# A change to a kernel

A Trainium2 kernel in raw Bass. Each change is traced through the code before it is run; then its result is given, and at the end why.

## The inputs

From the reference program:

~~~python
D_MODEL = 1024
BATCH = 1
SEQ = 256
DEPTH = 2
F_WIDTH = D_MODEL
F_GROUP_DIM = 128
F_GROUPS = F_WIDTH // F_GROUP_DIM
RET_HEADS = 4
RET_DK = D_MODEL // RET_HEADS
RET_DV = D_MODEL // RET_HEADS
RET_QK = RET_HEADS * RET_DK
RET_V = RET_HEADS * RET_DV
CHUNK = 128
ROPE_BASE = 10000.0
DECAY_OFFSET_FWD = 0.0
DECAY_OFFSET_BWD = 0.5
D_FF = 2816
CONV_WIDTH = 3
N_MOD = 6
EPS = 1e-6
IN_SIZES = (F_WIDTH, RET_QK, RET_QK, RET_V, RET_V, D_MODEL, D_MODEL)
D_IN = F_WIDTH + 2 * RET_QK + 2 * RET_V + 2 * D_MODEL
GRID_W = 64
CTX_LEN = 256
POOL_WINDOWS = (2, 4, 8, 16)
POOL_GROUPS = 4
POOL_GROUP_DIM = D_MODEL // 16
POOL_WIDTH = POOL_GROUPS * POOL_GROUP_DIM
SGU_CHUNK = 128
SGU_HEADS = 4
SGU_HEAD_DIM = D_MODEL // 16
SGU_WIDTH = SGU_HEADS * SGU_HEAD_DIM
NA_HEAD_DIM = 64
NA_HEADS = D_MODEL // 128
NA_WIDTH = NA_HEADS * NA_HEAD_DIM
NA_KH = 8
NA_KW = 16
ROPE_THETA = 10000.0
N_BRANCH = 3
D_FF_2 = 4 * D_MODEL
P_END = POOL_WIDTH
U_END = P_END + SGU_WIDTH
def setup_inputs(seed=0):
    out = dict(first_inputs(seed))
    for name, value in second_inputs(seed + 1).items():
        if name != "x":
            out[name + "_2"] = value
    return out
def setup_inputs(seed=0):
    import zlib
    import numpy as np
    out = dict(_drawn_inputs(seed))
    spreads = {}
    factors = {'norm1_g': 7.263,
     'norm2_g': 5.8,
     'conv_b': 6.13,
     'final_g': 7.514,
     'ctx_2': 21.432,
     'pool_scale_2': 2.693,
     'na_rpb_2': 61.472,
     'c_ctx_2': 8.0,
     'norm1_g_2': 3.673,
     'norm2_g_2': 4.448,
     'sgu_b_2': 5.993}
    for name, (base, spread) in spreads.items():
        noise = np.random.default_rng([zlib.crc32(name.encode()), seed]).standard_normal(out[name].shape)
        drawn = base * np.exp(spread * noise) if base else spread * noise
        out[name] = jnp.asarray(drawn.astype(out[name].dtype))
    for name, factor in factors.items():
        out[name] = (out[name] * factor).astype(out[name].dtype)
    return out
~~~

## The kernel

This version passes the check below. Parts that the changes do not touch are left out, as marked.

~~~python
from contextlib import ExitStack
import numpy as np
import concourse.bass as bass
from concourse import mybir
F32 = mybir.dt.float32
F32R = mybir.dt.float32r
ALU = mybir.AluOpType
ACT = mybir.ActivationFunctionType
AX_X = mybir.AxisListType.X
P = 128
D = 1024
DC = D // P
# ... lines 13 to 29 left out
PAIRS = HEADS2 // 2
BEHIND_SCORES = [["gp0"], ["gs0"], ["gp1"], ["gs1", "so1"]]
BEHIND_TRANSPOSES = [["po0"], ["so0"], ["po1"], ["ga0"]]
def layer_steps(layer):
    if layer < 2:
# ... lines 35 to 41 left out
        s += [("wo", 8, 8), ("n2", 0, 1)]
# ... lines 43 to 61 left out
    s += [("wo0", 4, 4), ("wo1", 4, 4), ("n2", 0, 1)] if ctx else [("wo", 8, 8), ("n2", 0, 1)]
# ... lines 63 to 86 left out
class Plan:
    def __init__(self):
# ... lines 89 to 91 left out
        for layer, name, units, groups in steps:
# ... lines 93 to 96 left out
        self.index, self.free_at = [], []
        unit = partial = group = 0
        for layer, name, units, groups in steps:
            self.step[layer, name] = (unit, units, group, groups)
            for i in range(units):
                if (layer, name) == (0, "in") and i % 4 == 0:
                    self.stream += [("mod", 0, q + i // 2) for q in (0, 1, DC, DC + 1)]
                if unit + i in self.ahead:
                    self.stream.append(("mod",) + self.ahead[unit + i])
                self.index.append(len(self.stream))
# ... lines 107 to 121 left out
    def schedule(self, first):
        self.ahead = {}
        behind_norm = {first[key] + NR - i for key in first if key[1] in ("in", "up0", "pu", "f0") for i in (1, 2)}
        at = 0
        for layer, name, offset, rate, blocks in SCHEDULE:
            at = max(at, first[layer, name] + offset)
            for n, (target, j) in enumerate(blocks):
                while any(at + rate * part in behind_norm for part in range(4)):
                    at += 1
                for part in range(4):
                    self.ahead[at + rate * part] = (target, 4 * j + part)
                end = at + 3 * rate
                at += 4 * rate
                need = (first[target, "n1"] if j < 4 else first[target, "n2"] if j < 10 else first[target, "dn0" if target < 2 else "d00"])
# ... lines 136 to 138 left out
PLAN = Plan()
# ... lines 140 to 146 left out
    for layer in range(4):
# ... lines 148 to 150 left out
    for layer in range(2):
        add(f"convw_{layer}", 3 * 2 * FC)
        add(f"convb_{layer}", 2 * FC)
    for layer in range(2, 4):
# ... lines 155 to 159 left out
def program(nc, t):
    with ExitStack() as ctx:
# ... lines 162 to 177 left out
        idle = sb("idle", [1, 16])
# ... lines 179 to 192 left out
        ones = sb("ones", [P, P])
# ... lines 194 to 272 left out
        s = {n: sem(n) for n in (
            "loaded", "idle", "y_added", "x_loaded", "ctx_loaded", "c_in", "early", "x_rest", "dftg_in", "rope1_in", "dfts_in", "decay_in", "loaded2", "small2", "bias_in",
# ... lines 275 to 287 left out
        def grp(layer, name, i=0, at=None):
# ... lines 289 to 293 left out
        def _(sp):
# ... lines 295 to 298 left out
            for n in range(NS):
                sp.dma_start(stage[:, n, :], t["stream"][n]).then_inc(arrived[n], 16)
                if n == 0:
                    sp.dma_start(cols[:, 0:EARLY], t["cols"][:, 0:EARLY]).then_inc(s["early"], 16)
# ... lines 303 to 313 left out
            cut = (PLAN.index[PLAN.step[2, "pu"][0]] - NS) // NS
# ... lines 315 to 342 left out
            cut2 = PLAN.index[PLAN.step[2, "f0"][0]] // NS
# ... lines 344 to 357 left out
        def _(pe):
# ... lines 359 to 369 left out
            def unit_ready(m):
                pe.wait_ge(unit_done, done_value(PLAN.index[m]))
# ... lines 372 to 386 left out
            def feature_block(layer, name, xh, xl, T, x_ready, k0=0, before=None,
                              after_norm=None):
                m0, nu, g0, ng = PLAN.step[layer, name]
                constant_products(layer, name)
                for i in range(nu):
# ... lines 392 to 400 left out
                    for n in range(ng):
# ... lines 402 to 404 left out
                        for k in range(KC):
                            c = k0 + KC * i + k
                            w = slice(k * COLS + n * P, k * COLS + (n + 1) * P)
                            first, final = i == 0 and k == 0, i == nu - 1 and k == KC - 1
# ... lines 409 to 411 left out
                        if i == nu - 1:
                            close_group(last, g0 + n)
                    if i < nu - 1:
                        last.then_inc(units_used, 1)
            def split_units(layer, name, xh, xl, whole, hooks):
                m0, nu, g0, ng = PLAN.step[layer, name]
                assert nu - whole <= NR
                def part(i, v, n):
# ... lines 420 to 423 left out
                    for k in range(KC):
# ... lines 425 to 429 left out
                        last = mm(out, w_lo[:, slot, w], xh[:, c, tok], start=False, stop=i == nu - 1 and k == KC - 1,
                                  skip_group_check=True)
                    if i == nu - 1 and n % 2:
# ... lines 433 to 440 left out
                for v in range(2):
                    for i in range(whole, nu):
# ... lines 443 to 448 left out
                        if v == 1 and i < nu - 1:
                            last.then_inc(units_used, 1)
            def half_passes(layer, name, xh, xl, passes, hooks, fresh=(0, 1)):
                m0, nu, g0, ng = PLAN.step[layer, name]
                assert nu <= NR
                for p, (tok, norm) in enumerate(passes):
                    for i in range(nu):
# ... lines 456 to 466 left out
                        for n in range(ng):
# ... lines 468 to 472 left out
                            for k in range(KC):
                                c = KC * i + k
                                w = slice(k * COLS + n * P, k * COLS + (n + 1) * P)
                                final = i == nu - 1 and k == KC - 1
# ... lines 477 to 479 left out
                            if p == 1 and i == nu - 1:
                                close_group(last, g0 + n)
                        if p == 1 and i < nu - 1:
                            last.then_inc(units_used, 1)
            def output_products(layer, xh, xl, T, x_ready):
                m0, nu, g0, ng = PLAN.step[layer, "wo"]
                for i in range(nu):
# ... lines 487 to 505 left out
            def token_block(layer, name, xh, xl, x_ready, width=COLS):
                m0, nu, g0, ng = PLAN.step[layer, name]
                kc = UNIT // width
                for i in range(nu):
# ... lines 510 to 512 left out
                    for n in range(ng):
# ... lines 514 to 517 left out
                        for k in range(kc):
                            c = kc * i + k
                            w = slice(k * width, (k + 1) * width)
                            first, final = i == 0 and k == 0, i == nu - 1 and k == kc - 1
# ... lines 522 to 524 left out
                        if i == nu - 1:
                            close_group(last, g0 + n)
                    if i < nu - 1:
                        last.then_inc(units_used, 1)
            def constant_products(layer, name):
                if (layer, name) in CONSTANT_BEFORE:
                    m0, nu, g0, ng = PLAN.step[layer, name]
                    out = open_group(g0)
                    for _ in range(2 if name == "ga1" else 1):
                        mm(out[:, 0:P], mean_D[:, :], ones[:, :], start=True, stop=True)
# ... lines 535 to 556 left out
            def fill_gap(layer, name, n):
                m0, nu, g0, ng = PLAN.step[layer, name]
                out = open_group(g0 + 3)
                for _ in range(n):
                    mm(out[:, 0:P], mean_D[:, :], ones[:, :], start=True, stop=True)
# ... lines 562 to 572 left out
            def input_products(L, xh, xl):
                m0, nu, g0, ng = PLAN.step[L, "in"]
                base = HREADY[L, "n1"]
                for i in range(nu):
# ... lines 577 to 618 left out
            for L in range(2):
# ... lines 620 to 688 left out
                def head_vars(hp):
# ... lines 690 to 692 left out
                    squares = sq2[:, hp, :, :].rearrange("p (i d) t -> p d i t", d=2)
                    for dc in range(2):
                        if hp and dc:
                            for i in range(2):
                                last = plain_by_halves(out[:, i * S:(i + 1) * S], mean_H[:, :], squares[:, dc, i], i == 1)
                        else:
                            last = mm(out[:, :], mean_H[:, :], squares[:, dc], start=dc == 0, stop=dc == 1)
# ... lines 700 to 723 left out
                norm_sums(L, "n2")
                fill_gap(L, "up0", 16)
                feature_block(L, "up0", hh, hl, S, h_ready(L, "n2"), after_norm=(L, "n2"))
# ... lines 727 to 731 left out
            for L in (2, 3):
# ... lines 733 to 756 left out
                def pool_and_mix():
# ... lines 758 to 763 left out
                    for fc in range(2):
                        g = grp(L, "mix", fc)
                        out = open_group(g)
                        for tk in range(T // P):
# ... lines 768 to 773 left out
                            for e in range(2):
                                hd = 2 * fc + e
                                last = mm(o[e], ones[32 * hd:32 * hd + 1, 0:64], sgub[32 * hd:32 * hd + 1, :],
# ... lines 777 to 845 left out
                                          start=kc == 0, stop=kc == 1, skip_group_check=True)
                    close_group(last, g)
                def run(name):
                    if name[0] == "g":
                        feature_block(L, name, h_hi[L], h_lo[L], T, nothing)
                    elif name[0] == "p":
                        def pool_ready(i):
                            for c in range(2):
                                wait_taken(pe, grp(L, "pool", c))
                        feature_block(L, name, b_hi[L], b_lo[L], T, pool_ready)
                    else:
                        feature_block(L, name, b_hi[L], b_lo[L], T, lambda i: pe.wait_ge(s["b_ready"], 2 * (L - 1)), k0=2)
                for p in range(PAIRS):
                    scores2(p)
                    for name in BEHIND_SCORES[p]:
                        run(name)
                    transposes(p)
                    for name in BEHIND_TRANSPOSES[p]:
                        run(name)
                    attend(p)
                run("ga1")
                def attention_ready(i):
                    pe.wait_ge(s["a_ready"], 3 * (L - 2) + 2 + i)
                    if i:
                        wait_taken(pe, grp(L, f"O{PAIRS - 1}"))
                feature_block(L, "ao0", b_hi[L], b_lo[L], T, attention_ready)
                feature_block(L, "ao1", b_hi[L], b_lo[L], T, nothing)
                def merged_ready(pair):
                    pe.wait_ge(s["mm_ready"], 4 + DC * (L - 2) + 2 * pair + 2)
                if L == 2:
                    feature_block(L, "wo0", h_hi[L], h_lo[L], T, merged_ready)
                    split_units(L, "wo1", h_hi[L], h_lo[L], 0, hooks={(1, 1, 0): lambda: norm_sums(2, "n2")})
                else:
                    output_products(L, h_hi[L], h_lo[L], T, merged_ready)
                    norm_sums(L, "n2")
                    fill_gap(L, "f0", 16)
                for half in range(2):
                    for b in range(4 * half, 4 * half + 4):
                        if L == 2 and b == 0:
                            half_passes(L, "f0", h_hi[L], h_lo[L], [(x_part, (2, "n2")), (ctx_part, (2, "c2"))],
                                        hooks={(0, 2, 0): lambda: norm_sums(2, "c2")})
                        else:
                            feature_block(L, f"f{b}", h_hi[L], h_lo[L], T, h_ready(L, "n2") if b == 0 else nothing,
                                          after_norm=None if b else (L, "n2"))
                    base = 32 * (L - 2) + 16 * half
                    feature_block(L, f"d{half}0", f_hi[L], f_lo[L], T, count("ff_ready", base))
                    if L == 2 and half:
                        split_units(L, "d11", f_hi[L], f_lo[L], 4, hooks={(1, 5, 0): lambda: norm_sums(3, "n1")})
                    else:
                        feature_block(L, f"d{half}1", f_hi[L], f_lo[L], T, nothing)
                if L == 3:
                    norm_sums(3, "nf")
        @block.scalar
        def _(act):
            A = nc.scalar.activation
            split = [0]
            used = [0]
            def make_hi(m):
                n = PLAN.index[m]
                act.wait_ge(arrived[n % NS], 16 * (n // NS + 1))
                if m >= NR:
                    kind, v = PLAN.free_at[m - NR]
                    if kind == "used":
                        act.wait_ge(units_used, v)
                    else:
                        wait_filled(act, v)
                A(w_hi[:, m % NR, :], stage[:, n % NS, :], ACT.Copy).then_inc(hi_ready, 1)
            def advance(n):
                for _ in range(n):
                    used[0] += 1
                    while split[0] < min(used[0] + NR, PLAN.units):
                        make_hi(split[0])
                        split[0] += 1
            def most_of(layer, name):
                advance(PLAN.step[layer, name][1] - 1)
                return PLAN.step[layer, name][2]
            def each(layer, name, do):
                g0 = most_of(layer, name)
                for n in range(PLAN.step[layer, name][3]):
                    wait_filled(act, g0 + n)
# ... lines 926 to 936 stand in the diff
                        act.wait_ge(s["sq_added"], ADDS_BEFORE[layer, name] + max(1, c - 4))
                    elif c >= 4:
                        act.wait_ge(s["sq_used"], c - 3)
                    elif nth:
                        wait_filled(act, grp(*NORMS[nth - 1]))
                    A(sq[:, c % 4, tok], X[:, half_of(name), c, :], ACT.Square).then_inc(s["sq_ready"], 1)
            def root(layer, name):
                g = grp(layer, name)
                wait_filled(act, g)
                A(std[:, tokens_of(name)], bank_of(g)[:, 0:S], ACT.Sqrt, bias=eps[:, :]).then_inc(taken[g % 8], 1)
            def highs(layer, name, behind=()):
                base, v, tok = HREADY[layer, name], half_of(name), tokens_of(name)
                shift = 0 if name[1] == "1" else 3 * DC
                for c in range(DC):
                    act.wait_ge(s["t_ready"], base + c + 1)
                    A(h_hi[layer][:, c, tok], tt[:, c % 4, tok], ACT.Identity,
                      bias=MOD[:, layer % 2, v, shift + c:shift + c + 1]).then_inc(s["hhi_ready"], 1)
# ... lines 954 to 961 stand in the diff
                root(layer, name)
                if name != "nf":
                    highs(layer, name)
            def first_norm(ready):
                def first_units(n):
                    for _ in range(n):
                        make_hi(split[0])
                        split[0] += 1
                squares(0, "n1", ready, range(DC))
                root(0, "n1")
                for c in range(DC):
                    if c % KC == 0:
                        first_units(3 if c else 0)
                        first_units(1)
                    act.wait_ge(s["t_ready"], c + 1)
                    A(h_hi[0][:, c, 0:S], tt[:, c % 4, 0:S], ACT.Identity, bias=MOD[:, 0, 0, c:c + 1]).then_inc(s["hhi_ready"], 1)
                first_units(3)
                used[0] = 12
            act.wait_ge(s["const_ready"], 4)
            A(idle[0:1, 15:16], ones[0:1, 0:1], ACT.Silu).then_inc(s["idle"], 1)
            act.wait_ge(s["c_in"], 16)
            A(cvec[:, 0, :], cvec[:, 0, :], ACT.Silu).then_inc(s["c_ready"], 1)
            for L in range(2):
                if L == 0:
                    first_norm(lambda c: act.wait_ge(s["x_loaded" if c < DC // 2 else "x_rest"], 16))
                    act.wait_ge(s["loaded"], 16)
                else:
                    norm(L, "n1", lambda c: wait_taken(act, grp(0, f"dn{c // 4}", c % 4)), n=FC // 2)
                    advance(12)
                g0 = grp(L, "in")
                for n in range(DC):
                    wait_filled(act, g0 + n)
                    if n < 4:
                        ins = A(uf[:, n % 2, n // 2 * COLS:(n // 2 + 1) * COLS], bank_of(g0 + n)[:, :], ACT.Copy)
                    else:
                        ins = A(q1[:, 2 * n - 8:2 * n - 6, :], bank_of(g0 + n)[:, :].rearrange("p (c t) -> p c t", c=2), ACT.Copy)
                    ins.then_inc(taken[(g0 + n) % 8], 1)
                    if n % 2:
                        advance(1)
                each(L, "F1", lambda n, b: A(AB[:, 2 * n:2 * n + 2, :], b[:, :].rearrange("p (c k) -> p c k", c=2), ACT.Copy))
                for nb in range(2):
                    each(L, f"k{nb}", lambda n, b: A(k1[:, 4 * nb + n, :], b[:, 0:S], ACT.Copy))
                for cc in range(DC // 2):
                    g = grp(L, "F2", cc)
                    wait_filled(act, g)
                    A(h_hi[L][:, 2 * cc:2 * cc + 2, S:T2], bank_of(g)[:, :].rearrange("p (c t) -> p c t", c=2),
                      ACT.Copy).then_inc(s["fhi_ready"], 1)
                for nb in range(2):
                    def with_sums(n, b, nb=nb):
                        for e in range(2):
                            at = slice((2 * nb + e) * DK1, (2 * nb + e + 1) * DK1)
                            ins = A(v1[:, n, at], b[:, e * DK1:(e + 1) * DK1], ACT.Copy, accum_out=vsum[:, nb, n, e:e + 1])
                        return ins
                    each(L, f"v{nb}", with_sums)
                each(L, "af0", lambda n, b: A(y1[:, n, :], b[:, 0:S], ACT.Sigmoid))
                each(L, "af1", lambda n, b: A(y1[:, 4 + n, :], b[:, 0:S], ACT.Sigmoid))
                def head_out(h):
                    g = grp(L, f"V{h}")
                    wait_filled(act, g)
                    out = bank_of(g)[:, :].rearrange("p (c t) -> p c t", c=2)
                    A(sq2[:, h // 2, 2 * (h % 2):2 * (h % 2) + 2, :], out, ACT.Square).then_inc(s["sq2_ready"], 1)
                    A(q1[:, 2 * h:2 * h + 2, :], out, ACT.Copy).then_inc(taken[g % 8], 1)
                head_out(0)
                head_out(1)
                advance(4)
                head_out(2)
                head_out(3)
                advance(4)
                for hp in range(2):
                    g = grp(L, f"R{hp}")
                    wait_filled(act, g)
                    A(std2[:, hp, :, :], bank_of(g)[:, :].rearrange("p (i t) -> p i t", i=2), ACT.Sqrt,
                      bias=eps[:, :]).then_inc(taken[g % 8], 1)
                def gate_sigmoid(nb):
                    g0 = most_of(L, f"g{nb}")
                    for n in range(4):
                        wait_filled(act, g0 + n)
                        A(g1[:, 4 * nb + n, :], bank_of(g0 + n)[:, 0:S], ACT.Sigmoid).then_inc(s["g_sig"], 1)
                    advance(1)
                gate_sigmoid(0)
# ... lines 1042 to 1054 left out
                norm(L, "n2", lambda c: wait_taken(act, grp(L, f"wo{c // 4}", c % 4)), n=8)
# ... lines 1056 to 1083 left out
                if L == 1:
                    act.wait_ge(s["ctx_loaded"], 16)
                    act.wait_ge(s["uu_ready"], FC)
                    squares(2, "c1", lambda c: None, range(DC))
# ... lines 1088 to 1093 left out
            for L in (2, 3):
                with_ctx = L == 2
                T = T2 if with_ctx else S
                if L == 2:
                    squares(2, "n1", lambda c: act.wait_ge(s["xf_ready"], c + 1), range(DC))
# ... lines 1099 to 1101 left out
                else:
# ... lines 1103 to 1107 left out
                    squares(3, "n1", added, range(DC))
                    root(3, "n1")
                    squares(3, "c1", lambda c: wait_taken(act, grp(2, "d10", c)), range(DC // 2))
                    highs(3, "n1", behind=(1, 3, 5))
                    advance(1)
                    squares(3, "c1", lambda c: wait_taken(act, grp(2, "d11", c // 2)), range(DC // 2, DC))
# ... lines 1114 to 1131 left out
                for tk in range(T // P):
                    nth = (0 if L == 2 else 4) + tk + 1
                    act.wait_ge(s["vvar_ready"], nth)
                    A(stats[:, tk, 10:11], stats[:, tk, 9:10], ACT.Sqrt).then_inc(s["vstd_ready"], 1)
# ... lines 1136 to 1226 left out
                if L == 2:
# ... lines 1228 to 1233 left out
                    squares(2, "n2", added, range(DC))
                    root(2, "n2")
                    squares(2, "c2", lambda c: wait_taken(act, grp(2, "wo0", c)), range(DC // 2))
                    highs(2, "n2", behind=(1, 3, 5))
                    squares(2, "c2", lambda c: wait_taken(act, grp(2, "wo1", c // 2)), range(DC // 2, DC))
# ... lines 1239 to 1241 left out
                else:
                    norm(L, "n2", lambda c: wait_taken(act, grp(L, f"wo{c // 4}", c % 4)), n=7)
# ... lines 1244 to 1269 left out
        def _(dve):
# ... lines 1271 to 1336 left out
            def advance(n):
                for _ in range(n):
                    used[0] += 1
                    if used[0] + NR <= PLAN.units:
                        while done[0] <= PLAN.index[used[0] + NR - 1]:
                            stream_unit()
# ... lines 1343 to 1351 left out
                unit_of_block(layer, name, PLAN.step[layer, name][1] - 1)
            def unit_of_block(layer, name, i):
                advance(1)
            def invert(layer, name):
                tok = tokens_of(name)
                wait_taken(dve, grp(layer, name))
                settle()
                do(V.reciprocal(rstd[:, tok], std[:, tok]))
            def scaled(layer, name, c):
                base, v, tok = HREADY[layer, name], half_of(name), tokens_of(name)
                if c >= 4:
                    dve.wait_ge(s["h_ready"], base + c - 3)
                do(V.scalar_tensor_tensor(tt[:, c % 4, tok], X[:, v, c, :], MUL[:, layer % 2, v, int(name[1]) - 1, c:c + 1],
                                          rstd[:, tok], ALU.mult, ALU.mult), s["t_ready"], base + c + 1)
            def rest(layer, name, c):
                base, v, tok = HREADY[layer, name], half_of(name), tokens_of(name)
                shift = 0 if name[1] == "1" else 3 * DC
                dve.wait_ge(s["hhi_ready"], base + c + 1)
                do(V.scalar_tensor_tensor(h_lo[layer][:, c, tok], tt[:, c % 4, tok], MOD[:, layer % 2, v, shift + c:shift + c + 1],
                                          h_hi[layer][:, c, tok].bitcast(F32), ALU.add, ALU.subtract), s["h_ready"], base + c + 1)
            def norm(layer, name, behind=(), at_six=None, first=0):
                invert(layer, name)
                advance(first)
                settle()
                scaled(layer, name, 0)
                scaled(layer, name, 1)
                for c in range(2, DC):
                    scaled(layer, name, c)
                    rest(layer, name, c - 2)
                    if c in behind:
                        advance(1)
                    if c == 6 and at_six:
                        at_six()
                rest(layer, name, DC - 2)
                rest(layer, name, DC - 1)
            def final_norm(layer):
                invert(layer, "nf")
                settle()
                last_norm = layer == 3
                for c in range(DC):
                    do(V.scalar_tensor_tensor(X[:, 0, c, :], X[:, 0, c, :], col("final2" if last_norm else "final1", c),
                                              rstd[:, 0:S], ALU.mult, ALU.mult),
                       s["out_ready" if last_norm else "xf_ready"], c + 1)
                advance(1)
            def prologue():
                for c in range(0, DC, KC):
                    if c == 0:
                        dve.wait_ge(s["early"], 16)
                        dve.wait_ge(s["x_loaded"], 16)
                        dve.wait_ge(s["x_rest"], 16)
                    for i in range(2 * KC):
                        if (c, i) == (0, 2):
                            invert(0, "n1")
                        stream_unit()
                    settle()
                    for k in range(KC):
                        scaled(0, "n1", c + k)
                    stream_unit()
                    for k in range(KC):
                        rest(0, "n1", c + k)
                    for _ in range(3):
                        stream_unit()
                used[0] = 2 * DC - NR
            def residual_half(layer, name, gate, v):
                g0 = PLAN.step[layer, name][2] + 2 * v
                for n in range(4):
                    c = 4 + n
                    if n % 2 == 0:
                        wait_filled(dve, g0 + n // 2)
                    if n == 0:
                        settle()
                    ins = V.scalar_tensor_tensor(X[:, v, c, :], bank_of(g0 + n // 2)[:, n % 2 * S:(n % 2 + 1) * S],
                                                 MOD[:, layer % 2, v, gate * DC + c:gate * DC + c + 1],
                                                 X[:, v, c, :], ALU.mult, ALU.add)
                    if n % 2:
                        take(ins, g0 + n // 2)
                    else:
                        do(ins)
            def residual(layer, name, nb, gate, T, start=0):
                g0, nu = PLAN.step[layer, name][2], PLAN.step[layer, name][1]
                before_norm = name in ("wo1", "dn1", "d11")
# ... lines 1433 to 1440 stand in the diff
                    if n == 0:
                        settle()
                    if T == T2:
                        do(V.scalar_tensor_tensor(X[:, 1, c, :], bank_of(g0 + n)[:, S:T2], MOD[:, layer % 2, 1, gate * DC + c:gate * DC + c + 1],
                                                  X[:, 1, c, :], ALU.mult, ALU.add))
                    take(V.scalar_tensor_tensor(X[:, 0, c, :], bank_of(g0 + n)[:, 0:S], MOD[:, layer % 2, 0, gate * DC + c:gate * DC + c + 1],
                                                X[:, 0, c, :], ALU.mult, ALU.add), g0 + n)
                if before_norm:
                    unit_of_block(layer, name, nu - 2)
                elif name != "d01":
                    last_of(layer, name)
            do(V.memset(mean_D[:, :], 1.0 / D), s["const_ready"], 1)
            do(V.memset(mean_H[:, :], 1.0 / DK1), s["const_ready"], 2)
            do(V.memset(ones[:, :], 1.0), s["const_ready"], 3)
            do(V.memset(eps[:, :], EPS), s["const_ready"], 4)
            for L in range(2):
                if L == 0:
                    prologue()
                    dve.wait_ge(s["loaded"], 16)
                    advance(NR)
                else:
                    norm(1, "n1")
                    advance(1)
                    advance(2 * DC)
                for name in ("k0", "k1"):
                    block_of(L, name)
                for cc in range(DC // 2):
                    g = grp(L, "F2", cc)
                    dve.wait_ge(s["fhi_ready"], 4 * L + cc + 1)
                    take(V.tensor_tensor(h_lo[L][:, 2 * cc:2 * cc + 2, S:T2], bank_of(g)[:, :].rearrange("p (c t) -> p c t", c=2),
                                         h_hi[L][:, 2 * cc:2 * cc + 2, S:T2].bitcast(F32), ALU.subtract), g)
                def centre_values(nb):
                    for tk in range(2):
                        wait_taken(dve, grp(L, f"v{nb}", tk))
                    do(V.tensor_scalar(vmean[:, nb, :, :], vsum[:, nb, :, :], 1.0 / DK1, None, ALU.mult))
                    settle()
                    for tk in range(2):
                        for e in range(2):
                            v = v1[:, tk, (2 * nb + e) * DK1:(2 * nb + e + 1) * DK1]
                            ins = V.tensor_scalar(v, v, vmean[:, nb, tk, e:e + 1], None, ALU.subtract)
                            if (tk, e) == (1, 1):
                                do(ins, s["v_ready"], 2 * L + nb + 1)
                            else:
                                do(ins)
                block_of(L, "v0")
                block_of(L, "v1")
                centre_values(0)
                block_of(L, "af0")
                centre_values(1)
                def decayed(h):
                    g = grp(L, f"S{h}")
                    wait_filled(dve, g)
                    if h >= 2:
                        wait_filled(dve, grp(L, f"V{h - 2}"))
                    if h == 0 and L == 0:
                        dve.wait_ge(s["decay_in"], 16)
                    take(V.tensor_tensor(probs1[:, h % 2, :, :], bank_of(g)[:, :].rearrange("p (j t) -> p j t", j=2),
                                         decay[:, h, :, :], ALU.mult), g)
                decayed(0)
                decayed(1)
                block_of(L, "af1")
                decayed(2)
                decayed(3)
                def gated_fourier(nb):
                    g0 = most_of(L, f"wf{nb}")
                    for n in range(4):
                        wait_filled(dve, g0 + n)
                        wait_taken(dve, grp(L, f"af{nb}", n))
                        take(V.tensor_tensor(y1[:, 4 * nb + n, :], bank_of(g0 + n)[:, 0:S], y1[:, 4 * nb + n, :], ALU.mult), g0 + n)
                    last_of(L, f"wf{nb}")
                gated_fourier(0)
                gated_fourier(1)
                def invert_heads(hp):
                    wait_taken(dve, grp(L, f"R{hp}"))
                    do(V.reciprocal(rstd2[:, hp, :, :], std2[:, hp, :, :]), s["rstd2_ready"], 2 * L + hp + 1)
                def silu_gate(nb):
                    g0 = most_of(L, f"g{nb}")
                    for n in range(4):
                        dve.wait_ge(s["g_sig"], DC * L + 4 * nb + n + 1)
                        take(V.tensor_tensor(g1[:, 4 * nb + n, :], bank_of(g0 + n)[:, 0:S], g1[:, 4 * nb + n, :], ALU.mult), g0 + n)
# ... lines 1521 to 1544 left out
                norm(L, "n2")
# ... lines 1546 to 1569 left out
            for L in (2, 3):
# ... lines 1571 to 1585 left out
                for tk in range(T // P):
                    nth = (0 if L == 2 else 4) + tk + 1
# ... lines 1588 to 1596 left out
                    do(V.reciprocal(stats[:, tk, 9:10], stats[:, tk, 8:9]), s["vvar_ready"], nth)
                for tk in range(T // P):
                    nth = (0 if L == 2 else 4) + tk + 1
                    dve.wait_ge(s["vstd_ready"], nth)
# ... lines 1601 to 1636 left out
                def maxima(p):
                    nth = PAIRS * (L - 2) + p
                    base = PREADY[L] + per * p
                    dve.wait_ge(s["bias_in"], 32 * (nth + 1))
                    settle()
                    for i in range(4):
                        qt, e = i // 2, i % 2
                        g = grp(L, f"X{2 * p + e}{'ab'[qt]}")
                        dve.wait_ge(s["ctx_copied"], 4 * nth + i + 1)
# ... lines 1646 to 1729 left out
                if L == 2:
                    residual_half(2, "wo1", 2, 0)
                    norm(2, "n2", behind=(3, 5, 6), at_six=lambda: residual_half(2, "wo1", 2, 1))
                    advance(1)
                    norm(2, "c2")
                else:
                    residual(L, "wo1", 1, 2, T)
                    norm(L, "n2")
# ... lines 1738 to 1763 left out
        def _(pool):
# ... lines 1765 to 1772 left out
            def add_squares(layer, name):
                nth = NORMS.index((layer, name))
                at = ADDS_BEFORE[layer, name]
                tok = tokens_of(name)
                wait_filled(pool, grp(*NORMS[nth - 1]))
# ... lines 1778 to 1783 left out
            for L in range(2):
# ... lines 1785 to 1816 left out
                add_squares(L, "n2")
# ... lines 1818 to 1826 left out
            for L in (2, 3):
# ... lines 1828 to 1907 left out
                add_squares(L, "n2")
# ... lines 1909 to 1917 left out
NORMS = [(0, "n1"), (0, "n2"), (1, "n1"), (1, "n2"), (2, "c1"), (1, "nf"), (2, "n1"), (2, "n2"), (2, "c2"), (3, "n1"), (3, "c1"),
         (3, "n2"), (3, "nf")]
WHOLE_SUM = [(2, "c1")]
ADDS = {_k: 0 if _k == (0, "n1") else DC - 1 if _k in WHOLE_SUM else DC // 2 - 1 for _k in NORMS}
ADDS_BEFORE = {_k: sum(ADDS[_m] for _m in NORMS[:_i]) for _i, _k in enumerate(NORMS)}
SQ_BEFORE = {_k: DC * _i for _i, _k in enumerate(NORMS)}
HREADY = {_k: DC * _i for _i, _k in enumerate([_m for _m in NORMS if _m[1] != "nf"])}
# ... lines 1925 to 1935 left out
for _m, _n in enumerate(PLAN.index):
    STREAM_UNIT[_n] = _m
def unit_of(inputs, entry):
    if entry[0] == "mod":
        _, layer, q = entry
        w = inputs["ada_w"][layer] if layer < 2 else inputs["w_mod_2"][layer - 2]
        return w[:, P * q:P * (q + 1)].T
    _, layer, name, i = entry
# ... lines 1944 to 1946 left out
    if layer < 2:
# ... lines 1948 to 1950 left out
        if name[:-1] in order and name[-1] in "01":
            w, c = inputs["w_in"][layer], D * order.index(name[:-1]) + COLS * int(name[-1])
# ... lines 1953 to 2029 left out
    for layer in range(4):
# ... lines 2031 to 2065 left out
~~~

## The check

Each version is built for the chip and then run in the instruction-level simulator with its race detector on. The run must end, and the outputs must be finite and agree with the reference within bounds. A version can fail by a data race, a semaphore race, a deadlock, NaN or inf, wrong values, a read of memory that it has not written, or a refusal by the build. The simulator fills memory that was never written with NaN and refuses most reads of bytes that still belong to an earlier tile.

## Change 1, to the kernel above

~~~diff
--- before.py
+++ after.py
@@ -926,11 +926,14 @@
                     do(n, bank_of(g0 + n)).then_inc(taken[(g0 + n) % 8], 1)
                 if PLAN.step[layer, name][1]:
                     advance(1)
-            def squares(layer, name, ready, chunks):
+            def root_table(layer, name):
+                nth = NORMS.index((layer, name))
+                A(idle[0:1, nth:nth + 1], ones[0:1, 0:1], ACT.Sqrt).then_inc(s["idle"], 1)
+            def squares(layer, name, ready, chunks, table=True):
                 nth = NORMS.index((layer, name))
                 tok = tokens_of(name)
-                if 0 in chunks:
-                    A(idle[0:1, nth:nth + 1], ones[0:1, 0:1], ACT.Sqrt).then_inc(s["idle"], 1)
+                if 0 in chunks and table:
+                    root_table(layer, name)
                 for c in chunks:
                     ready(c)
                     if c >= 4 and nth:
@@ -954,8 +957,12 @@
                     if c in behind:
                         advance(1)
             def norm(layer, name, ready, n=0):
-                advance(n - 3)
-                squares(layer, name, ready, range(DC // 2))
+                early = 2 if (layer, name) == (0, "n2") else 1 if n > 3 else 0
+                advance(n - 3 - early)
+                if early:
+                    root_table(layer, name)
+                advance(early)
+                squares(layer, name, ready, range(DC // 2), table=not early)
                 advance(2)
                 squares(layer, name, ready, range(DC // 2, DC))
                 advance(1)
@@ -1433,8 +1440,8 @@
                 ahead = 0
                 if layer != 2 and name[:2] == "wo":
                     ahead = 1 if nb == 0 else -1
-                for i in range(start, (nu - 2 if before_norm else nu - 1) + ahead):
-                    advance(1)
+                spare = (nu - 2 if before_norm else nu - 1) + ahead
+                advance(spare - start)
                 for n in range(4):
                     c = 4 * nb + n
                     wait_filled(dve, g0 + n)
~~~

### Trace

**Step 1. The hunks.**
- Hunk 1, scalar block: the dummy Sqrt moves out of `squares` into `root_table(layer, name)`. It touches `idle[0:1, nth:nth+1]`, `ones[0:1, 0:1]` and `s["idle"]`. `squares` gains `table=True`.
- Hunk 2, scalar block: `norm` computes `early` as 2, 1 or 0, and splits `advance(n - 3)` into `advance(n - 3 - early)` and `advance(early)` with `root_table` between them. The first `squares` gets `table=not early`. The touched state is `used[0]`, `split[0]`, `hi_ready` and `idle`.
- Hunk 3, vector block: in `residual`, the loop of `advance(1)` becomes `advance(spare - start)`. It touches `used[0]` and `done[0]`, and through `stream_unit` the stage slots.

**Step 2. How many dummy Sqrts does each norm issue?**
Before, `norm` issued one, because `range(DC // 2)` holds 0, while the second call with `range(4, 8)` issued none. After, if `early` is 0 then `table` is `True` and `squares` calls `root_table` once. If `early` is 1 or 2, `norm` calls it once and `table` is `False`. The second `squares` call keeps `table=True`, but `0 in chunks` is false for chunks 4 to 7. That gives one in every case. Direct callers such as `squares(0, "n1", ready, range(DC))`, `squares(2, "c1", ...)`, `squares(2, "n2", ...)` and `squares(3, "n1", ...)` use the default and still issue one. `squares(3, "c1", ..., range(DC // 2, DC))` still issues none. Each norm therefore adds the same 1 to `s["idle"]`, so any final total in omitted lines sees the same number.

**Step 3. Does the unit count of the scalar `advance` stay equal?**
- (0, "n2"), n = 8: before 5; after 8-3-2 = 3, then 2, sum 5.
- (1, "n2"), n = 8: before 5; after 4, then 1, sum 5.
- (1, "n1"), n = `FC // 2`, with FC = 2816/128 = 22, so 11: before 8; after 7, then 1, sum 8.
- (3, "n2"), n = 7: before 4; after 3, then 1, sum 4.
- A call with the default n = 0: `early` is 0, `advance(-3)` runs `range(-3)`, which is empty, and `advance(0)` is also empty, as before.

At the edge n = 4 the first call is `advance(0)` and the second `advance(1)`, total 1 as before. A negative first count together with a positive `early` would inflate the total. It needs n - 3 < `early`, and the condition `n > 3` bars that for `early` 1, while (0, "n2") has n = 8. The order of `make_hi(m)` calls is the same, with the same waits on `arrived`, `units_used` and `wait_filled`.

**Step 4. Can the earlier dummy be caught by a wait, or hold something back?**
`A(idle[0:1, nth:nth + 1], ones[0:1, 0:1], ACT.Sqrt)` has no wait before it of its own. At the four norms of Step 3 it now stands one or two `make_hi` calls earlier. The following `make_hi` may wait for an `arrived` slot or a PE group, but the dummy is needed by no printed reader. Nothing downstream of it depends on where it sits relative to `hi_ready`, because that semaphore is raised by the Copy instructions alone. A cycle would need an added or raised wait, a removed increment or an increment moved behind a wait, and none exists. Sequence at (0, "n2"): three Copies, Sqrt, two Copies, Squares of chunks 0 to 3.

**Step 5. Are the operands of the moved Sqrt ready and free?**
`ones` is written by `V.memset(ones[:, :], 1.0)` with `const_ready` 3. The scalar queue runs `act.wait_ge(s["const_ready"], 4)` ahead of the first norm, so the read is covered for all later positions. No printed line writes `ones` again. The destination `idle` is `[1, 16]` in SBUF. `NORMS` has 13 entries, so `nth` lies in 0 to 12, and the Silu dummy uses column 15. The (0, "n2") norm writes column 1 and (3, "n2") column 11. Each column is written once, so there is no write-after-write pair. The operand shapes `[1, 1]` with an immediate scale are those of the old instruction, and fp32 at any whole element is aligned.

**Step 6. Does the table change alter values of the Copies now behind the Sqrt?**
The question is whether `ACT.Copy` in `make_hi` could run with a set that lacks it. The Trainium skill, in "ScalarE: Activation LUTs", states that cheap functions, copy included, appear in every set as filler, and that a pass of the compiler back end puts a load before every activation that needs one. A Copy behind the Sqrt therefore gets its right result. `ACT.Square` followed the Sqrt already, and `root` then uses Sqrt itself. That page's warning about a silent wrong result for a missing function is closed by the same inserted loads. No Sigmoid or Silu stands between the new and old positions: only `make_hi` runs there, and it issues only Copies.

**Step 7. Names and scope.**
`root_table` is defined just before `squares` inside the scalar function and does not collide with `root`. The local integer `early` in `norm` does not shadow the dictionary key in `s["early"]`. `NORMS` is a module global defined after `program`, but it is read when the function runs, as `squares` did. `NORMS.index((layer, name))` is still computed inside `squares`, where `elif nth:` needs it.

**Step 8. The vector loop.**
Before: `range(start, B)` with B = (nu - 2 or nu - 1) + `ahead`. After: `spare` = B and `advance(B - start)`. Its body is `for _ in range(n): used[0] += 1` followed by the streaming test, so one call with n equals n calls with 1. With, as an illustration, nu = 8, "wo0", layer 0: B = 7 + 1 = 8, eight trips either way. With "wo1": B = 6 - 1 = 5, five either way. With nu = 4, start = 4 and `d11`-like B = 2, `range(4, 2)` is empty and `range(-2)` is empty. The loop variable `i` is not read below: the next loop uses `n`, and the tail uses `nu - 2`. `unit_of_block(layer, name, nu - 2)` and `last_of` remain, so the emitted vector stream is unchanged instruction for instruction.

**Step 9. Semaphore ordering of `idle`.**
Could a wait on `idle` in omitted lines expect a value at a certain place? All printed increments of it are by ACT, on one queue in a fixed order, and the k-th increment is still from the k-th dummy: no other dummy lies within the few `make_hi` calls that one moves across. A threshold wait would be met by the same instruction, only earlier in the stream. That dummy carries no data another engine uses in the printed lines.

**Step 10. Weighing.**
Hunk 3 is a rewrite with an identical stream. Hunks 1 and 2 only move a few tiny Sqrts ahead of one or two Copies, to load the table sooner. The riskiest new placement is the Sqrt at (0, "n2") before two `make_hi` calls. Its read is closed by `act.wait_ge(s["const_ready"], 4)`, and its write by the private column `nth`. The forecast is that the version passes.

Verdict before the run: it passes the check (chance of passing: 96 in 100).

### Result

The version passed the check.

## Why change 1 passed

A near version deadlocked:

~~~text
DeadlockException: Deadlock detected!
simulate(): machine quiescent with 40 timeline(s) still parked — deadlock:
  core 0 I-10248: parked on SemWait { wait: SyncWait { sync_type: semaphore, id: 122, ant_name: Some("unit_done"), wait_mode: sem_ge_imm, wait_value: Some(490), wait_reg: None }, receive_overhead_ns: 29 }
  core 0 I-10
~~~

From that version to this one:

~~~diff
--- before.py
+++ after.py
@@ -1440,5 +1440,5 @@
                 ahead = 0
                 if layer != 2 and name[:2] == "wo":
-                    ahead = 1 if nb == 0 else -1 - layer % 2
+                    ahead = 1 if nb == 0 else -1
                 spare = (nu - 2 if before_norm else nu - 1) + ahead
                 advance(spare - start)
~~~

The easiest place to break is the vector engine's count of consumed units in `residual`. It must equal the old loop's count, because the vector `advance` calls `stream_unit()` only as far as `PLAN.index[used[0] + NR - 1]`. `advance(spare - start)` runs the same body the same number of times as `for i in range(start, ...)`, and both do nothing when the count is negative.

The line that keeps the ledger balanced is `ahead = 1 if nb == 0 else -1`: the unit taken early at wo0 is given back at wo1. The near version had `-1 - layer % 2`, which is -2 for layers 1 and 3. There +1 and -2 sum to -1, and no printed line makes up the missing advance, so the vector engine streams behind.

The message shows a `sem_ge_imm` wait on `unit_done` for 490 that never ends. The printed waiter is `pe.wait_ge(unit_done, done_value(PLAN.index[m]))`; that it is I-10248, and which layer it serves, is likely rather than printed. Restoring -1 is the only difference between the two versions.

On the scalar side the split advances keep their sum (5, 8, 5 and 4 at the four norms of Step 3), and each norm still issues one dummy Sqrt. The rule, that every unit is advanced in time for its waiter, comes from the code and the message.

The trace in hindsight. The forecast was right. Step 8 decided it: the single call advances as often as the loop, with "wo1" still on `6 - 1 = 5`. Step 3 did the same for the scalar engine. Step 8 compared old and new counts but did not say why +1 at wo0 must cancel -1 at wo1, which is what the near version exposes. Its nu = 8 for layer 0 and the case nu = 4 with start = 4 were illustrations; the layer 0 entries named wo0 and wo1 are in left-out lines. Step 9's doubt about unseen waits on `idle` is settled for the simulator by the pass; a chip run was not run.

To carry over. When a loop of per-unit advances becomes one counted call, check that the count is equal for each layer and name, including negative counts, and that early and late corrections such as `ahead` still sum to zero over the pair.
